# A change to a kernel

A Trainium2 kernel in raw Bass. Each change is traced through the code before it is run; then its result is given, and at the end why.

## The inputs

From the reference program:

~~~python
D_MODEL = 1024
BATCH = 1
SEQ = 256
DEPTH = 2
N_MEM = 256
MIX_HALF = D_MODEL // 2
A_HEADS = 4
A_HEAD_DIM = MIX_HALF // A_HEADS
DILATED_GROUPS = ((128, 1), (512, 4), (2048, 16))
PAD_MULTIPLE = 2048
RG_WIDTH = MIX_HALF
RG_BLOCKS = 4
RG_BLOCK_DIM = RG_WIDTH // RG_BLOCKS
RG_C = 8.0
CONV_WIDTH = 4
POOL_WINDOWS = (2, 4, 8, 16)
POOL_GROUP_DIM = D_MODEL // len(POOL_WINDOWS)
XA_HEADS = 4
XA_HEAD_DIM = D_MODEL // XA_HEADS
D_FF = 4 * D_MODEL
IN_COLS = 3 * MIX_HALF + 2 * RG_WIDTH
N_EVEN = (DEPTH + 1) // 2
N_ODD = DEPTH // 2
EPS = 1e-6
MEM_LEN = 256
HEAD_DIM = 64
N_CONV_GROUPS = 6
CONV_CH = N_CONV_GROUPS * HEAD_DIM
CONV_WIDTH_2 = 31
N_Q_HEADS = 6
N_KV_HEADS = 2
SWA_Q = N_Q_HEADS * HEAD_DIM
SWA_KV = N_KV_HEADS * HEAD_DIM
WINDOW = 128
BLOCK = 128
N_MEM_HEADS = 4
MEM_W = N_MEM_HEADS * HEAD_DIM
D_MIX = CONV_CH + SWA_Q + MEM_W
D_IN = 2 * CONV_CH + SWA_Q + 2 * SWA_KV + MEM_W
D_FF_2 = 2816
ROPE_THETA = 10000.0
_drawn_inputs = setup_inputs
def setup_inputs(seed=0):
    out = dict(first_inputs(seed))
    for name, value in second_inputs(seed + 1).items():
        if name != "x":
            out[name + "_2"] = value
    return out
def setup_inputs(seed=0):
    import zlib
    import numpy as np
    out = dict(_drawn_inputs(seed))
    spreads = {}
    factors = {'mem_norm_g': 8.0,
     'mix_norm_g': 4.711,
     'xattn_norm_g': 8.0,
     'ev_q_norm_g': 8.0,
     'ev_k_norm_g': 8.0,
     'ev_gate_a_b': 8.0,
     'ev_gate_x_b': 8.0,
     'xa_q_norm_g': 8.0,
     'xa_k_norm_g': 8.0,
     'ffn1_norm_2': 5.941,
     'mix_norm_2': 5.474,
     'conv_b_2': 3.491,
     'conv_ln_g_2': 18.051,
     'conv_ln_b_2': 21.975,
     'swa_q_norm_2': 8.0,
     'swa_k_norm_2': 8.0,
     'swa_sinks_2': 32.4,
     'mem_norm_2': 8.0,
     'mem_q_norm_2': 8.0,
     'mem_k_norm_2': 8.0,
     'ffn2_norm_2': 6.538}
    for name, (base, spread) in spreads.items():
        noise = np.random.default_rng([zlib.crc32(name.encode()), seed]).standard_normal(out[name].shape)
        drawn = base * np.exp(spread * noise) if base else spread * noise
        out[name] = __import__('jax').numpy.asarray(drawn.astype(out[name].dtype))
    for name, factor in factors.items():
        out[name] = (out[name] * factor).astype(out[name].dtype)
    return out
~~~

## The kernel

This version passes the check below. Parts that the changes do not touch are left out, as marked.

~~~python
from contextlib import ExitStack
import concourse.bass as bass
from concourse import mybir
import numpy as np
F32, F32R, BF16, I32 = mybir.dt.float32, mybir.dt.float32r, mybir.dt.bfloat16, mybir.dt.int32
ACT, ALU, AX = mybir.ActivationFunctionType, mybir.AluOpType, mybir.AxisListType
P = 128
S, D = 256, 1024
NT, KC = S // P, D // P
EPS = 1e-6
UNIT = 2048
SLOTS = 3
# ... lines 13 to 17 left out
    at, out = 0, {}
# ... lines 19 to 50 left out
    def mark(self, name, *key, n=1):
        signal = "vector_step" if name in VECTOR_STEPS else name
        sem = self.sem(signal)
        self.counts[signal] += n
        assert (name, key) not in self.values, (name, key)
        self.values[name, key] = self.counts[signal]
        return sem, n
    def landed(self, name, *key):
        return self.mark(name, *key, n=16)
    def at(self, name, *key):
        signal = "vector_step" if name in VECTOR_STEPS else name
        return self.sem(signal), self.known[name, key] if self.known else 1
class Buffers:
    def __init__(self, nc, ctx):
# ... lines 65 to 70 left out
        self.xT = sb("xT", [P, KC, 2, S], F32R)
# ... lines 72 to 104 left out
    def pair(self, bank):
        return self.ps[:, bank, :].rearrange("p (k n) -> p k n", k=2)
# ... lines 107 to 137 left out
    def k_rows(self, pair):
        return self.arena[:, 10 + pair, :].rearrange("p (t n) -> p t n", t=NT)
# ... lines 140 to 148 left out
L_FFA, L_CONV, L_QK, L_MQ, L_MK, L_MV, L_WO, L_FFB = 0, 33, 36, 38, 40, 41, 42, 46
# ... lines 150 to 159 left out
SWA, MEM = range(0, 6), range(6, 10)
class Window:
# ... lines 162 to 174 left out
    def scores(self, b, pair, t):
        n = P * self.tiles(pair, t)
        return b.ps[:, 2 * (pair % 2) + t, 0:2 * n].rearrange("p (s n) -> p s n", s=2)
    def tiles(self, pair, t):
        return t + 1 if pair < 3 else NT
    def column(self, pair, mm, t):
        return P * (2 * mm + t) - (P if pair < 3 and mm else 0)
    def width(self, pair):
        return 3 * P if pair < 3 else 4 * P
def window_rows(b, heads):
    if heads == SWA:
        at, dst = b.ps[:, 6:8, 0:390], b.arena[:, 9, 0:768]
    else:
        at, dst = b.ps[:, 4:6, 0:260], b.arena[:, 10, 512:1024]
# ... lines 189 to 194 left out
def tensor_program(nc, b, M):
    pe, ps, at, mark = nc.tensor, b.ps, M.at, M.mark
    ident = b.c("ident")
    def tile(out, u, j, src, k, first, last):
        s, cs = u % SLOTS, slice(j * P, j * P + P)
        pe.matmul(out, b.w_hi[:, s, cs], src[:, k, 0, :], start=first, stop=False)
        pe.matmul(out, b.w_lo[:, s, cs], src[:, k, 0, :], start=False, stop=False)
        return pe.matmul(out, b.w_hi[:, s, cs], src[:, k, 1, :], start=False, stop=last)
    def wide_tile(bank, u, j, src, k, first, last):
        s, cs = u % SLOTS, slice(j * P, j * P + P)
        hi, lo = b.w_hi[:, s, cs], b.w_lo[:, s, cs]
        if first:
            pe.matmul(ps[:, bank, :].rearrange("p (a n) -> p a n", a=2), hi, src[:, k, :, :], start=True, stop=False)
            return pe.matmul(ps[:, bank, 0:S], lo, src[:, k, 0, :], start=False, stop=last)
        pe.matmul(ps[:, bank, 0:S], lo, src[:, k, 0, :], start=False, stop=False)
        return pe.matmul(ps[:, bank, :].rearrange("p (a n) -> p a n", a=2), hi, src[:, k, :, :], start=False, stop=last)
    def up_unit(u, bank, of=None):
        pe.wait_ge(*at("lo", u))
        if of is None:
            for h in range(2):
                for k in range(KC):
                    last = wide_tile(bank + h, u, 2 * k + h, b.xT, k, k == 0, k == KC - 1)
        else:
            for k in range(KC):
                pe.wait_ge(*at("xlo", of, k))
                for h in range(2):
                    last = wide_tile(bank + h, u, 2 * k + h, b.xT, k, k == 0, k == KC - 1)
        last.then_inc(*mark("unit", u))
    def head_unit(u, bank, of=None):
        pe.wait_ge(*at("lo", u))
        out = b.pair(bank)
        for k in range(KC):
            if of is not None:
                pe.wait_ge(*at("xlo", of, k))
            for h in range(2):
                last = tile(out[:, h, :], u, 2 * k + h, b.xT, k, k == 0 and h == 0, k == KC - 1 and h == 1)
        last.then_inc(*mark("unit", u))
    def rows_part(u, out, t, src, ks, pitch, off, first, last_k):
        s, ts, n = u % SLOTS, slice(t * P, t * P + P), out.shape[-1]
        for j, k in enumerate(ks):
            cs = slice(off + j * pitch, off + j * pitch + n)
            h, l = src[:, k, 0, ts], src[:, k, 1, ts]
            pe.matmul(out, h, b.w_hi[:, s, cs], start=(first and j == 0), stop=False)
            pe.matmul(out, h, b.w_lo[:, s, cs], start=False, stop=False)
            last = pe.matmul(out, l, b.w_hi[:, s, cs], start=False, stop=(last_k and j == len(ks) - 1))
        return last
    def rows_units(u0, banks, src, halves, n, per_unit):
        for i, k in enumerate(range(0, KC, per_unit)):
            u, ks = u0 + i, list(range(k, k + per_unit))
            pe.wait_ge(*at("lo", u))
            for t in range(NT):
                for h in range(halves):
                    last = rows_part(u, ps[:, banks[t][h], 0:n], t, src, ks, halves * n, h * n, k == 0, k + per_unit == KC)
                if t == 0 and k + per_unit == KC:
                    last.then_inc(*mark("tile0", u))
            last.then_inc(*mark("unit", u))
    def value_unit(u, bank):
        pe.wait_ge(*at("lo", u))
# ... lines 253 to 273 stand in the diff
                    if bk < 3:
                        last.then_inc(*mark("xo", f, bk))
            last.then_inc(*mark("unit", u))
    def column_sums(name, src, bank, at_col=0):
        for t in range(NT):
            last = pe.matmul(ps[:, bank, at_col + t:at_col + t + 1], src[:, t * P:t * P + P], b.c("ones")[:, 0:1],
                             start=True, stop=True)
        last.then_inc(*mark("csum", name))
    def stream_sums(f, bank):
        pe.wait_ge(*(at("sqsum_x0") if f == "x0" else at("sqsum", f, KC - 1)))
        column_sums(f, b.acc(), bank)
    def memory_sums(tag, bank):
        pe.wait_ge(*at("sqsum_m", tag))
        column_sums(tag, b.acc_m(), bank)
    def spread(f, bank):
        pe.wait_ge(*at("diag", f))
        n = 2 if f == "ffn1_1" else 1
        pe.matmul(ps[:, bank, 0:n * S], b.c("ones"), b.ff[:, 2:2 + n, :].rearrange("p a n -> p (a n)"), start=True,
                  stop=True).then_inc(*mark("spread", f))
    def chunk_transposes(bank, rows, n):
        for j in range(n):
            last = pe.transpose(ps[:, bank, j * P:j * P + P], rows[:, j * P:(j + 1) * P], ident)
        return last
    def key_columns(l, pair, banks):
        tag = f"xk{l}{pair}"
        for t in range(NT):
            pe.wait_ge(*at("hrow", tag, t))
            chunk_transposes(banks[t], b.k_rows(pair)[:, t, :], 4).then_inc(*mark("ctr", tag, t))
    def scores(tag, i, hd, bank):
        masked = hd.get("neg") is not None
        if masked:
            pe.matmul(ps[:, bank, :], b.ident_b[:, :], hd["neg"], start=True, stop=False)
        for t in range(NT):
            for j, (q, k) in enumerate(zip(hd["q"], hd["k"])):
                last = pe.matmul(ps[:, bank, HALVES[t]], q[:, t * P:t * P + P], k, start=(j == 0 and not masked),
                                 stop=(j == len(hd["q"]) - 1 and (t == 1 or not masked)))
        last.then_inc(*mark("sc", tag, i))
    def turned(tag, i, bank):
        pb = b.pb(tag)[:, (i % 2) * 512:(i % 2) * 512 + 512].rearrange("p (t n) -> p t n", t=NT)
        pe.wait_ge(*at("pn", tag, i))
        for t in range(NT):
            for mm in range(NT):
                last = pe.transpose(ps[:, bank, mm * S + t * P:mm * S + t * P + P], pb[:, t, mm * P:mm * P + P], ident)
        last.then_inc(*mark("pt", tag, i))
    def product(tag, i, hd, bank):
        ptb = b.ptb(tag)[:, (i % 2) * 512:(i % 2) * 512 + 512]
        pe.wait_ge(*at("ptc", tag, i))
        for cc, (p0, p1, off) in enumerate(hd["place"]):
            for mm in range(NT):
                last = pe.matmul(ps[p0:p1, bank, off:off + S], hd["v"](mm, cc), ptb[:, mm * S:mm * S + S],
                                 start=(mm == 0), stop=(mm == NT - 1))
        last.then_inc(*mark("pv", tag, i))
    def feed_forward(f, u, gated, after_first, after_second, in_down=None):
        n = FF2_UPS if gated else FF1_UPS
# ... lines 328 to 349 left out
        for oc in range(KC):
# ... lines 351 to 353 left out
            for kc in range(per_out):
# ... lines 355 to 363 left out
                elif kc == per_out - 1:
# ... lines 365 to 369 left out
    def start_unit(u, bank):
        for k in range(KC):
# ... lines 372 to 374 left out
            for h in range(2):
                last = wide_tile(bank + h, u, 2 * k + h, b.xT, k, k == 0, k == KC - 1)
# ... lines 377 to 383 left out
    spread("x0", 4)
# ... lines 385 to 389 left out
    rows_units(U_QK, ((4, 5), (6, 7)), b.xT, 2, 512, 2)
    pe.wait_ge(*at("conv", 3))
# ... lines 392 to 400 left out
    rows_units(U_V, ((0,), (1,)), b.xT, 1, 512, 4)
# ... lines 402 to 409 left out
    def keys_pair(l, pair, banks):
        rows_units(U_KEYS[l][pair], ((banks[0],), (banks[1],)), b.memT, 1, 512, 4)
# ... lines 412 to 433 left out
        last = rows_part(u, ps[:, 6 + t, :], t, b.memT, [0, 1, 2, 3], 512, 0, True, False)
# ... lines 435 to 439 left out
        last = rows_part(u + 1, ps[:, 6 + t, :], t, b.memT, [4, 5, 6, 7], 512, 0, False, True)
# ... lines 441 to 450 left out
    def even_chunk(k):
        pe.wait_ge(*(at("ylo") if k < 4 else at("olo", "at0", 1 if k < 6 else 3)))
    out_projection(U_WO, "xat0", ((4, 5), (0, 1), (2, 3), (6, 7)), even_chunk)
# ... lines 454 to 457 left out
    def cross(l, f, out):
# ... lines 459 to 493 left out
        def chunk(k):
# ... lines 495 to 502 left out
            pe.wait_ge(*at("olo", tag, h))
        out_projection(U_O[l], out, ((0, 1), (2, 3), (4, 5), (6, 7)), chunk)
# ... lines 505 to 507 left out
    def spread_in_6(f):
        return lambda: spread(f, 6)
    feed_forward("mlp0", U_FF[0], False, sums_in_6("mlp0"), spread_in_6("mlp0"))
    pe.wait_ge(*at("lo", U_POOL))
    for g in range(4):
        for j in range(2):
            pe.wait_ge(*at("xlo", "mix1", 2 * g + j))
        for t in range(NT):
            s, ts, out = U_POOL % SLOTS, slice(t * P, t * P + P), ps[:, 2 * t + g // 2, HALVES[g % 2]]
            for j in range(2):
                h, l = b.xT[:, 2 * g + j, 0, ts], b.xT[:, 2 * g + j, 1, ts]
# ... lines 519 to 531 left out
        last = pe.matmul(ps[:, bank, off + P:off + S], b.slot2(6)[:, 1, kc * P:kc * P + P], am[:, 1, g, P:S],
                         start=False, stop=True)
# ... lines 534 to 550 left out
    for l in range(2):
        u0 = U_LAYER + PER_LAYER * l
        fa, mx, fb = f"ffn1_{l}", f"mix_{l}", f"ffn2_{l}"
# ... lines 554 to 567 left out
        spread(mx, 4)
        head_unit(u0 + L_CONV + 2, 2)
        rows_units(u0 + L_QK, ((5,), (6,)), b.xT, 1, 512, 4)
        pe.wait_ge(*at("factor", mx))
        rows_units(u0 + L_MQ, ((7,), (4,)), b.xT, 1, 384, 4)
# ... lines 573 to 580 left out
        pe.wait_ge(*at("scaled", f"conv{l}", 2))
# ... lines 582 to 605 left out
        def window_product(i):
            group, v = (SWA, W.v) if i < 3 else (MEM, W.mv)
# ... lines 608 to 628 left out
                pe.matmul(ps[:, 4, 0:S], b.tap_diagonal(j), yp[:, 2, j:j + S], start=(j == 0),
                          stop=(j == 30)).then_inc(*mark("tapmm", l, j))
        pe.wait_ge(*at("qkcol", l, 1))
        window_scores(0)
        window_scores(1)
        memory_tile(u0 + L_MV, 1, 6)
        third_channel(5)
        def memory_columns(name, rows):
            pe.wait_ge(*at("hrow", f"{name}{l}", 1))
            for t in range(NT):
                for j in range(2):
                    last = pe.transpose(ps[:, 5, (2 * t + j) * P:(2 * t + j + 1) * P], rows[:, t, j * P:(j + 1) * P], ident)
            last.then_inc(*mark("ctr", f"{name}{l}"))
        memory_columns("mk", W.mk_rows)
        def rows_turned(group):
            rows = window_rows(b, group)[1]
            pe.wait_ge(*at("orow", l, group.start))
            for k in range(len(group) // 2):
                bank = 2 if group == MEM else (6, 6, 7)[k]
                for t in range(NT):
                    last = pe.transpose(ps[:, bank, (k % 2) * S + t * P:(k % 2) * S + t * P + P], rows[:, t, k * P:k * P + P],
                                        ident)
            last.then_inc(*mark("otr", l, group.start))
        for i in range(5):
            window_turned(i)
            if i == 0:
                pe.wait_ge(*at("mkcol", l))
                memory_columns("mq", qr[:, :, 512:768])
                pe.wait_ge(*at("vcopy", tag, 1))
                pe.wait_ge(*at("mvcopy", l))
                pe.wait_ge(*at("hrow", f"mq{l}", 0))
            third_channel(5)
            if i == 3:
                pe.wait_ge(*at("third", l))
                pe.wait_ge(*at("mqcol", l))
            window_product(i)
            if i + 2 < 5:
                if i == 1:
                    pe.wait_ge(*at("mqcol", l))
                window_scores(i + 2)
            third_channel(4)
            if i == 3:
                rows_turned(SWA)
        def conv_sums():
            pe.wait_ge(*at("third", l))
            pe.wait_ge(*at("taps", l))
            for k in range(3):
                last = pe.matmul(ps[:, 3, 0:S], b.c("ones"), yc[:, k, :], start=(k == 0), stop=(k == 2))
            last.then_inc(*mark("chsum", l))
        def conv_variance():
            pe.wait_ge(*at("csq", l))
            for t in range(NT):
                for k in range(3):
                    last = pe.matmul(ps[:, 1, t:t + 1], lt[:, k, t * P:t * P + P], b.c("ones")[:, 0:1], start=(k == 0),
# ... lines 683 to 703 stand in the diff
def down_ends(gated):
    per_out = 2 * (FF2_UPS if gated else FF1_UPS)
    ends = {((i + 1) * per_out - 1) // 16: i for i in range(KC)}
    return [ends.get(d) for d in range(per_out // 2)]
def out_ready(M, f, u, gated, i):
    per_out = 2 * (FF2_UPS if gated else FF1_UPS)
    tiles = (i + 1) * per_out
    first = u + (2 * FF2_UPS if gated else FF1_UPS)
    return M.at("oc", f, i) if tiles % 16 else M.at("unit", first + tiles // 16 - 1)
def scalar_program(nc, b, M, d):
    act, ps, at, mark, landed = nc.scalar, b.ps, M.at, M.mark, M.landed
    done_units = [0]
    def highs(upto):
        while done_units[0] <= min(upto, N_UNITS - 1):
            u = done_units[0]
            s, w = u % SLOTS, width(u)
            act.wait_ge(*at("d_w%d" % s, u))
            if u >= SLOTS:
                act.wait_ge(*at("unit", u - SLOTS))
            act.activation(b.w_hi[:, s, 0:w], b.raw[:, s, 0:w], ACT.Copy).then_inc(*mark("hi", u))
            done_units[0] += 1
    def gain_of(f):
        return b.g1("g_joined") if f == "ffn1_1" else b.gain(f)
    def x_high(f, c):
        act.activation(b.xT[:, c, 0, :], b.x[:, c, :], ACT.Copy, scale=gain_of(f)[:, c:c + 1]).then_inc(*mark("xhi", f, c))
    def x_chunk(f, c):
        act.wait_ge(*at("xadd", f, c))
        if f == "out":
            if c >= 4:
                act.wait_ge(*at("sqsum", f, max(c - 4, 1)))
            act.activation(b.sq(c), b.x[:, c, :], ACT.Square).then_inc(*mark("sq", f, c))
            act.activation(b.tmp[:, c // 2, HALVES[c % 2]], b.x[:, c, :], ACT.Copy,
                           scale=b.gain("final_1")[:, c:c + 1]).then_inc(*mark("xg", c))
            return
        x_high(f, c)
        if f == "ffn1_1":
            if c >= 2:
                act.wait_ge(*at("sqsum", f, c - 2))
                act.wait_ge(*at("sqsum_j", c - 2))
            act.activation(b.ff[:, 2 + c % 2, :], b.x[:, c, :], ACT.Square).then_inc(*mark("sq", f, c))
            act.activation(b.ff[:, 4 + c % 2, :], b.x[:, c, :], ACT.Square,
                           scale=b.gain("final_0")[:, c:c + 1]).then_inc(*mark("sq_j", c))
            return
        if c >= 4:
            act.wait_ge(*at("sqsum", f, max(c - 4, 1)))
        act.activation(b.sq(c), b.x[:, c, :], ACT.Square).then_inc(*mark("sq", f, c))
    def x_pair(f, bk):
        act.wait_ge(*at("xadd", f, 2 * bk + 1))
        for c in (2 * bk, 2 * bk + 1):
            x_high(f, c)
        if bk >= 2:
            act.wait_ge(*at("sqsum", f, 2 * bk - 3))
        act.activation(b.sq_pair(bk), b.x[:, 2 * bk:2 * bk + 2, :], ACT.Square).then_inc(*mark("sq", f, 2 * bk + 1))
    def factor(f, bank):
        act.wait_ge(*at("spread", f))
        if f == "ffn1_1":
            act.activation(b.ff[:, 1, :], ps[:, bank, S:2 * S], ACT.Copy).then_inc(*mark("factor_j"))
        act.activation(b.factor(), ps[:, bank, 0:S], ACT.Copy).then_inc(*mark("factor", f))
    def second_half(u, tmp, bank, name, j, free=None):
# ... lines 763 to 765 left out
        act.activation(tmp, ps[:, bank:bank + 2, S:2 * S], ACT.Copy).then_inc(*mark("half", name, j))
# ... lines 767 to 787 left out
    def turned(tag, i, bank):
# ... lines 789 to 791 left out
        act.activation(b.ptb(tag)[:, (i % 2) * 512:(i % 2) * 512 + 512], ps[:, bank, :],
                       ACT.Copy).then_inc(*mark("ptc", tag, i))
    def head_high(tag, i, ks, bank, free):
        n = ks.stop - ks.start
        act.wait_ge(*at("unit", free))
        act.wait_ge(*at("pv", tag, i))
        act.activation(b.xT[:, ks, 0, :], ps[:, bank, 0:n * S].rearrange("p (k n) -> p k n", k=n),
                       ACT.Copy).then_inc(*mark("ohi", tag, i))
    def key_copies(tag, dst8, banks, pair):
        for t in range(NT):
            act.wait_ge(*at("ctr", tag, t))
            act.activation(dst8[:, 4 * pair:4 * pair + 4, t * P:t * P + P],
                           ps[:, banks[t], :].rearrange("p (k n) -> p k n", k=4), ACT.Copy).then_inc(*mark("kcol", tag, t))
    def value_copy(l, h, bank):
        act.wait_ge(*at("unit", U_VALUES[l][h]))
        act.wait_ge(*at("root", "mem1"))
        for t in range(NT):
            c = act.activation(b.vx()[:, t, 256 * h:256 * h + 256], ps[:, bank, HALVES[t]], ACT.Copy,
                               scale=b.stat[:, RM][:, t:t + 1])
        c.then_inc(*mark("vxcopy", l, h))
    def memory_high(tag, src, c):
        act.activation(b.memT[:, c, 0, :], src[:, c, :], ACT.Copy, scale=b.gain(tag)[:, c:c + 1]).then_inc(*mark("mhi", tag, c))
    def feed_forward(f, u, gated, nxt, spare=None):
        n = FF2_UPS if gated else FF1_UPS
        for j in range(n):
            if gated:
# ... lines 818 to 829 left out
                act.activation(b.hT[:, 2 * j:2 * j + 2, 0, :], b.hid(6), ACT.Copy).then_inc(*mark("hhi", f, j))
            else:
# ... lines 832 to 836 left out
                act.activation(b.hT[:, 2 * j:2 * j + 2, 0, :], b.hid(4 + j % 2), ACT.Copy).then_inc(*mark("hhi", f, j))
        for dn, oc in enumerate(down_ends(gated)):
            v = u + (2 * n if gated else n) + dn
            if oc is not None:
# ... lines 841 to 843 left out
                act.activation(b.ff[:, 0, :], ps[:, 4 + oc % 4, S:2 * S], ACT.Copy).then_inc(*mark("ohalf", f, oc))
# ... lines 845 to 859 left out
    for half in range(2):
# ... lines 861 to 865 left out
        act.activation(b.w_hi[:, 0, cs], b.raw[:, 0, cs], ACT.Copy).then_inc(*mark("hi_half", half))
# ... lines 867 to 917 left out
    for t in range(NT):
        act.activation(b.arena[:, 7, t * 512:t * 512 + 512], ps[:, t, :], ACT.Copy,
# ... lines 920 to 922 left out
    for t in range(NT):
        act.wait_ge(*at("ctr", "k", t))
        act.activation(b.quad(4)[:, :, t * P:t * P + P], ps[:, 6 + t, :].rearrange("p (k n) -> p k n", k=4),
                       ACT.Copy).then_inc(*mark("kcol", "k", t))
# ... lines 927 to 929 left out
    def key_squares(l, pair, banks):
        u = U_KEYS[l][pair]
        if pair:
            act.wait_ge(*at("hms", f"xk{l}0", 1))
        head_squares(f"xk{l}{pair}", [ps[:, banks[t], :] for t in range(NT)], [b.half(15, t) for t in range(NT)],
# ... lines 935 to 954 left out
    act.activation(b.xT[:, 0:4, 0, :], b.quad(8), ACT.Copy).then_inc(*mark("yhi"))
# ... lines 956 to 963 left out
    for bk in range(4):
        x_pair("xat0", bk)
    highs(U_WO + 6)
    def cross(l, out):
# ... lines 968 to 1003 left out
        for bk in range(4):
            x_pair(out, bk)
# ... lines 1006 to 1018 left out
    for t in range(NT):
        act.activation(b.slot2(6)[:, t, :].rearrange("p (a n) -> p a n", a=2), ps[:, 2 * t:2 * t + 2, :], ACT.Copy,
# ... lines 1021 to 1024 left out
    for bk in range(4):
        x_pair("xat1", bk)
# ... lines 1027 to 1057 left out
    for l in range(2):
        u0 = U_LAYER + PER_LAYER * l
        fa, mx, fb = f"ffn1_{l}", f"mix_{l}", f"ffn2_{l}"
# ... lines 1061 to 1069 left out
        act.wait_ge(*at("scaled", f"conv{l}", 2))
        act.activation(z6[:, 3:6, :], z6[:, 3:6, :], ACT.Sigmoid).then_inc(*mark("conv_sg", l))
        others = iter(range(31))
        def diagonals(n):
            act.wait_ge(*at("d_par", l))
            for _ in range(n):
# ... lines 1076 to 1080 left out
                act.activation(b.tap_diagonal(j), b.c("ident"), ACT.Copy,
# ... lines 1082 to 1090 left out
        for t, bank in enumerate((7, 4)):
            act.wait_ge(*at("tile0", u0 + L_MQ + 1) if t == 0 else at("unit", u0 + L_MQ + 1))
            act.activation(W.v[:, t, :, 0:64], ps[:, bank, 256:384].rearrange("p (h c) -> p h c", h=2), ACT.Copy,
# ... lines 1094 to 1098 left out
        def sides(dst, src, scale=1.0):
            for side in range(2):
                ss = slice(64 * side, 64 * side + 64)
                i = act.activation(dst[ss, side, :], src[ss, :], ACT.Copy, scale=scale if scale == 1.0 else scale[ss, :])
            return i
        for t in range(NT):
            ts = slice(t * P, t * P + P)
            act.wait_ge(*at("ctr", f"qk{l}", t))
            act.activation(W.q[:, :, ts], ps[:, 1 + t, 0:384].rearrange("p (k n) -> p k n", k=3), ACT.Copy)
# ... lines 1108 to 1116 left out
                src, n = W.scores(b, i, t), P * W.tiles(i, t)
                for side in range(2):
                    at0 = W_NM + WH * t + 2 * i + side
                    e = act.activation(W.p[i % 2][:, t, side, 0:n], src[:, side, :], ACT.Exp, bias=b.stat[:, at0:at0 + 1])
            e.then_inc(*mark("ex", tag, i))
        def turned_copy(i):
            act.wait_ge(*at("pt", tag, i))
            if i >= 2:
                act.wait_ge(*at("pv", tag, i - 2))
            n = W.width(i)
            act.activation(W.pt[i % 2][:, :, 0:n], ps[:, W.banks[i % 2], 0:n], ACT.Copy).then_inc(*mark("ptc", tag, i))
        def memory_keys():
            act.wait_ge(*at("ctr", f"mk{l}"))
            for t in range(NT):
                for j in range(2):
                    q = sides(W.mk[:, j, :, t * P:t * P + P], ps[:, 5, (2 * t + j) * P:(2 * t + j + 1) * P],
                              b.lp("mk_g")[:, j:j + 1])
            q.then_inc(*mark("mkcol", l))
        def memory_queries():
            act.wait_ge(*at("ctr", f"mq{l}"))
            act.wait_ge(*at("mq_gain", l))
            pv = ps[:, 5, :].rearrange("p (t k n) -> p k t n", t=NT, k=2)
            for j in range(2):
                q = act.activation(W.mq[:, j, :].rearrange("p (t n) -> p t n", t=NT), pv[:, j, :, :], ACT.Copy,
                                   scale=b.lp("mq_g")[:, j:j + 1])
            q.then_inc(*mark("mqcol", l))
        highs(u0 + L_MK + 3)
        soft(0)
        soft(1)
        act.wait_ge(*at("unit", u0 + L_MV))
        act.wait_ge(*at("root", f"mem2_{l}"))
        for t in range(NT):
            c = act.activation(W.mv[:, t, :, 0:64], ps[:, 6, HALVES[t]].rearrange("p (h c) -> p h c", h=4), ACT.Copy,
                               scale=b.stat[:, RM][:, t:t + 1])
        c.then_inc(*mark("mvcopy", l))
        memory_keys()
        for i in range(5):
            turned_copy(i)
            if i == 0:
                memory_queries()
            if i in (1, 2, 3):
                soft(i + 1)
            if i == 2:
                act.wait_ge(*at("sinkarg", l))
                sk = b.by_head(W_SINK, SWA)
                act.activation(sk, sk, ACT.Exp).then_inc(*mark("sinkexp", l))
            if i < 2:
                diagonals(8 + 4 * i)
            if i == 0:
                highs(u0 + L_MV + 3)
            if i == 2:
                diagonals(8)
                act.wait_ge(*at("tapmm", l, 30))
                act.activation(yc[:, 2, :], ps[:, 4, 0:S], ACT.Identity, bias=b.lp("conv_b")[:, 2:3]).then_inc(*mark("third", l))
        act.wait_ge(*at("otr", l, SWA.start))
        act.activation(b.xT[:, 0:2, 0, :], b.pair(6), ACT.Copy)
        act.activation(b.xT[:, 2, 0, :], ps[:, 7, 0:S], ACT.Copy).then_inc(*mark("ohi", tag, SWA.start))
        act.wait_ge(*at("centred", l))
        act.activation(lt, yc, ACT.Square).then_inc(*mark("csq", l))
        act.wait_ge(*at("otr", l, MEM.start))
        act.activation(b.xT[:, 3:5, 0, :], b.pair(2), ACT.Copy).then_inc(*mark("ohi", tag, MEM.start))
        highs(u0 + L_WO + 3)
        act.wait_ge(*at("cnormed", l))
        for k in range(3):
            sg = act.activation(lt[:, k, :], yc[:, k, :], ACT.Sigmoid, scale=b.lp("ln_g")[:, k:k + 1],
                                bias=b.lp("ln_b")[:, k:k + 1])
        sg.then_inc(*mark("csg", l))
        act.wait_ge(*at("conv_gate", l))
        act.activation(b.xT[:, 5:8, 0, :], ya, ACT.Copy).then_inc(*mark("ychi", l))
        highs(u0 + L_WO + 5)
        for bk in range(4):
            x_pair(fb, bk)
        highs(u0 + L_WO + 6)
        feed_forward(fb, u0 + L_FFB, True, "ffn1_1" if l == 0 else "out", memory_in_down(1) if l == 0 else None)
    for p in range(2):
        act.wait_ge(*at("done", 2 * p + 1))
        act.dma_start(d["out"][:, 2 * (2 * p + 1):2 * (2 * p + 1) + 2, :],
                      b.tmp[:, 4 + 2 * p + 1, :].rearrange("p (k n) -> p k n", k=2)).then_inc(*landed("d_out_b", p))
def vector_program(nc, b, M, d):
    dve, ps, at, mark = nc.vector, b.ps, M.at, M.mark
    done_units = [1]
    def lows(upto):
        while done_units[0] <= min(upto, N_UNITS - 1):
            u = done_units[0]
            done_units[0] += 1
            s, w = u % SLOTS, width(u)
            dve.wait_ge(*at("hi", u))
            dve.tensor_tensor(b.w_lo[:, s, 0:w], b.raw[:, s, 0:w], b.w_hi[:, s, 0:w].bitcast(F32),
                              ALU.subtract).then_inc(*mark("lo", u))
    def gain_of(f):
        return b.g1("g_joined") if f == "ffn1_1" else b.gain(f)
    def x_low(f, c):
        dve.wait_ge(*at("xhi", f, c))
        dve.scalar_tensor_tensor(b.xT[:, c, 1, :], b.x[:, c, :], gain_of(f)[:, c:c + 1], b.xT[:, c, 0, :].bitcast(F32),
                                 ALU.mult, ALU.subtract).then_inc(*mark("xlo", f, c))
    def x_pairs(f, u0):
        def add(bk):
            dve.wait_ge(*(at("xo", f, bk) if bk < 3 else at("unit", u0 + 3)))
            xs = b.x[:, 2 * bk:2 * bk + 2, :]
            dve.tensor_tensor(xs, b.pair(4 + bk), xs, ALU.add).then_inc(*mark("xadd", f, 2 * bk + 1))
        def low(bk):
            x_low(f, 2 * bk)
            x_low(f, 2 * bk + 1)
        add(0)
        add(1)
        low(0)
        add(2)
        low(1)
        add(3)
        low(2)
        low(3)
    def mean(f, bank):
        dve.wait_ge(*at("csum", f))
        dve.tensor_scalar(b.stat[:, EM], ps[:, bank, 0:2], EPS / D, EPS * EPS, ALU.mult, ALU.add).then_inc(*mark("em", f))
        dve.tensor_scalar(b.stat[:, MS], ps[:, bank, 0:2], 1.0 / D, EPS, ALU.mult, ALU.add).then_inc(*mark("ms", f))
    def memory_mean(tag, bank):
        dve.wait_ge(*at("csum", tag))
        dve.tensor_scalar(b.stat[:, EMM], ps[:, bank, 0:2], EPS / D, EPS * EPS, ALU.mult, ALU.add)
# ... lines 1235 to 1287 left out
    def key_rows(l, pair, banks):
        head_norms(f"xk{l}{pair}", [b.k_rows(pair)[:, t, :] for t in range(NT)], [ps[:, banks[t], :] for t in range(NT)],
                   [b.half(15, t) for t in range(NT)], 2, 256, 32 + 4 * pair, EMM, ("ms_m", "mem1"))
# ... lines 1291 to 1321 left out
    def head_low(tag, i, ks, bank):
        n = ks.stop - ks.start
        dve.wait_ge(*at("ohi", tag, i))
        dve.tensor_tensor(b.xT[:, ks, 1, :], ps[:, bank, 0:n * S].rearrange("p (k n) -> p k n", k=n),
                          b.xT[:, ks, 0, :].bitcast(F32), ALU.subtract).then_inc(*mark("olo", tag, i))
    def feed_forward(f, u, gated, nxt, spare=None, in_up=None):
# ... lines 1328 to 1372 left out
        for dn, oc in enumerate(down_ends(gated)):
# ... lines 1374 to 1424 left out
    def even_conv(ch):
# ... lines 1426 to 1428 left out
        for j in range(1, 4):
# ... lines 1430 to 1432 left out
            i.then_inc(*(mark("conv", ch) if j == 3 else mark("conv_tap", ch, j)))
# ... lines 1434 to 1457 left out
    for l, (q, k, w) in enumerate((("ev_q", "ev_k", P), ("xq0", "xk0", 256), ("xq1", "xk1", 256))):
# ... lines 1459 to 1516 left out
    dve.tensor_tensor(b.xT[:, 0:4, 1, :], b.quad(8), b.xT[:, 0:4, 0, :].bitcast(F32), ALU.subtract).then_inc(*mark("ylo"))
# ... lines 1518 to 1635 left out
    for l in range(2):
        u0 = U_LAYER + PER_LAYER * l
        fa, mx, fb = f"ffn1_{l}", f"mix_{l}", f"ffn2_{l}"
# ... lines 1639 to 1655 left out
        def conv_scaled(j):
            dve.wait_ge(*at("factor", mx))
            dve.wait_ge(*at("unit", u0 + L_CONV + j))
            dve.tensor_tensor(z6[:, 2 * j:2 * j + 2, :], b.pair(j), wide_factor(2),
                              ALU.mult).then_inc(*mark("scaled", f"conv{l}", j))
# ... lines 1661 to 1671 left out
        def run_taps(n):
            for _ in range(n):
                j, ch = next(taps, (None, None))
                if j is None:
                    return
                if j == 0:
                    dve.wait_ge(*at("glu", l))
                    i = dve.tensor_scalar(yc[:, ch, :], yp[:, ch, 0:S], cw[:, ch:ch + 1], b.lp("conv_b")[:, ch:ch + 1],
                                          ALU.mult, ALU.add)
                else:
                    dve.wait_ge(*at("tap", l, j - 1, ch))
                    i = dve.scalar_tensor_tensor(yc[:, ch, :], yp[:, ch, j:j + S], cw[:, 3 * j + ch:3 * j + ch + 1],
                                                 yc[:, ch, :], ALU.mult, ALU.add)
                i.then_inc(*(mark("taps", l) if (j, ch) == (30, 1) else mark("tap", l, j, ch)))
        run_taps(4)
        lows(u0 + L_QK + 3)
        run_taps(4)
# ... lines 1689 to 1707 left out
        dve.tensor_tensor(x2, x2, r1, ALU.add).then_inc(*mark("rot", l))
        lows(u0 + L_MQ + 3)
        head_norms(f"mq{l}", [qr[:, t, 512:768] for t in range(NT)], [ps[:, bank, 0:256] for bank in (7, 4)],
                   [b.arena[:, 14, 512 + 256 * t:768 + 256 * t] for t in range(NT)], 4, 64, 32, EM, ("em", mx))
        tag = f"sw{l}"
        head_norms(f"mk{l}", [W.mk_rows[:, t, :] for t in range(NT)], [ps[:, 5, HALVES[t]] for t in range(NT)],
                   [W.mk_junk[:, t, :] for t in range(NT)], 4, 64, 64, EMM, ("ms_m", f"mem2_{l}"))
        def soft(i):
            nm = b.by_head(W_NM, range(2 * i, 2 * i + 2))
            dve.wait_ge(*at("sc", tag, i))
            for t in range(NT):
                m = dve.tensor_reduce(nm[:, t, :], W.scores(b, i, t), AX.X, ALU.max, negate=True)
            if i < 3:
                m.then_inc(*mark("rowmax", tag, i))
                dve.wait_ge(*at("neg_sink", l))
                dve.wait_ge(*at("rowmax", tag, i))
                sink = b.stat[:, W_NSINK + 2 * i:W_NSINK + 2 * i + 2].unsqueeze(1).broadcast_to([P, NT, 2])
                m = dve.tensor_tensor(nm, nm, sink, ALU.min)
            m.then_inc(*mark("mx", tag, i))
        soft(0)
        soft(1)
        def sink_arguments():
            dve.wait_ge(*at("mx", tag, 2))
            dve.tensor_tensor(b.by_head(W_SINK, SWA), b.by_head(W_NM, SWA), b.lp("sinks").unsqueeze(1).broadcast_to([P, NT, 6]),
                              ALU.add).then_inc(*mark("sinkarg", l))
        def normalized_rows(group):
            den, n = b.by_head(W_DEN, group), len(group)
            src, dst = window_rows(b, group)
            sums = src[:, :, :, 64]
            dve.wait_ge(*at("pv", tag, group[-1] // 2))
            if group == SWA:
                dve.wait_ge(*at("sinkexp", l))
                dve.tensor_tensor(den, sums, b.by_head(W_SINK, SWA), ALU.add).then_inc(*mark("den", tag, 0))
                dve.wait_ge(*at("den", tag, 0))
            dve.reciprocal(den, den if group == SWA else sums).then_inc(*mark("rden", tag, group.start))
            dve.wait_ge(*at("rden", tag, group.start))
            for t in range(NT):
                o = dve.tensor_tensor(dst[:, t, :].rearrange("p (h c) -> p h c", h=n), src[:, t, :, 0:64],
                                      den[:, t, :].unsqueeze(2).broadcast_to([P, n, 64]), ALU.mult)
            o.then_inc(*mark("orow", l, group.start))
        def row_lows(group):
            dve.wait_ge(*at("ohi", tag, group.start))
            parts = ((slice(3, 5), b.pair(2)),) if group == MEM else ((slice(0, 2), b.pair(6)), (slice(2, 3), ps[:, 7:8, 0:S]))
            for ks, src in parts:
                o = dve.tensor_tensor(b.xT[:, ks, 1, :], src, b.xT[:, ks, 0, :].bitcast(F32), ALU.subtract)
            o.then_inc(*mark("olo", tag, group.start))
        lows(u0 + L_MQ + 4)
        run_taps(9)
        soft(2)
        run_taps(3)
        lows(u0 + L_MK + 3)
        sink_arguments()
        soft(3)
        run_taps(8)
        soft(4)
        lows(u0 + L_MV + 3)
        normalized_rows(SWA)
        run_taps(62)
        row_lows(SWA)
        dve.wait_ge(*at("chsum", l))
        dve.scalar_tensor_tensor(yc, ps[:, 3, 0:S].unsqueeze(1).broadcast_to([P, 3, S]), -1.0 / 384, yc, ALU.mult,
                                 ALU.add).then_inc(*mark("centred", l))
        normalized_rows(MEM)
        dve.wait_ge(*at("csum", f"conv{l}"))
        dve.tensor_scalar(b.stat[:, W_VAR], ps[:, 1, 0:2], 1.0 / 384, EPS, ALU.mult, ALU.add).then_inc(*mark("cms", l))
        row_lows(MEM)
        dve.wait_ge(*at("root", f"conv{l}"))
        for t in range(NT):
            g = dve.tensor_scalar(b.ff[:, 2, t * P:t * P + P], b.c("ident"), b.stat[:, W_VAR][:, t:t + 1], None, ALU.mult)
        g.then_inc(*mark("diag", f"conv{l}"))
        dve.wait_ge(*at("spread", f"conv{l}"))
        dve.tensor_tensor(yc, yc, ps[:, 1, 0:S].unsqueeze(1).broadcast_to([P, 3, S]), ALU.mult).then_inc(*mark("cnormed", l))
        dve.wait_ge(*at("cnormed", l))
        for k in range(3):
            g = dve.tensor_scalar(ya[:, k, :], yc[:, k, :], b.lp("ln_g")[:, k:k + 1], b.lp("ln_b")[:, k:k + 1],
                                  ALU.mult, ALU.add)
        g.then_inc(*mark("caffine", l))
        dve.wait_ge(*at("caffine", l))
        dve.wait_ge(*at("csg", l))
        dve.tensor_tensor(ya, ya, lt, ALU.mult).then_inc(*mark("conv_gate", l))
        dve.wait_ge(*at("ychi", l))
        dve.tensor_tensor(b.xT[:, 5:8, 1, :], ya, b.xT[:, 5:8, 0, :].bitcast(F32),
                          ALU.subtract).then_inc(*mark("yclo", l))
        lows(u0 + L_WO + 3)
        lows(u0 + L_WO + 4)
        x_pairs(fb, u0 + L_WO)
        lows(u0 + L_WO + 6)
        feed_forward(fb, u0 + L_FFB, True, "ffn1_1" if l == 0 else "out", memory_in_down(1) if l == 0 else None)
    mean("out", 0)
    diagonal("out")
    dve.wait_ge(*at("spread", "out"))
    for p in range(4):
        dve.wait_ge(*at("xg", 2 * p + 1))
        dve.tensor_tensor(b.hid(4 + p), b.hid(p), ps[:, 0, 0:S].unsqueeze(1).broadcast_to([P, 2, S]),
                          ALU.mult).then_inc(*mark("done", p))
def gpsimd_program(nc, b, M):
    pool, at, mark = nc.gpsimd, M.at, M.mark
    def power(dst, src, n, done):
        pool.tensor_tensor(dst, src, b.mhalf[:, 0:n], ALU.pow).then_inc(*done)
    def root(f):
        pool.wait_ge(*at("ms", f))
        power(b.stat[:, RX], b.stat[:, MS], 2, mark("root", f))
    def memory_root(tag):
        pool.wait_ge(*at("ms_m", tag))
        power(b.stat[:, RM], b.stat[:, MM], 2, mark("root", tag))
    def head_roots(tag, col, heads):
        for t in range(NT):
            pool.wait_ge(*at("hms", tag, t))
            ss = b.stat[:, col + t * heads:col + (t + 1) * heads]
            power(ss, ss, heads, mark("hroot", tag, t))
    def key_roots(l, pair):
        head_roots(f"xk{l}{pair}", 32 + 4 * pair, 2)
    def query_roots(l):
        for h in range(4):
            pool.wait_ge(*at("qms", l, h))
            ss = b.stat[:, HEADS + 2 * h:HEADS + 2 * h + 2]
            power(ss, ss, 2, mark("qroot", l, h))
    def square_sums(f, pairs):
        for c in range(1, KC):
            pool.wait_ge(*at("sq", f, c | 1 if pairs else c))
            if c == 1 and not pairs:
                pool.wait_ge(*at("sq", f, 0))
            if c > 1:
# ... lines 1831 to 1871 left out
    pool.wait_ge(*at("conv", 3))
# ... lines 1873 to 1885 left out
    for l in range(2):
        fa, mx, fb = f"ffn1_{l}", f"mix_{l}", f"ffn2_{l}"
# ... lines 1888 to 1911 left out
        power(b.stat[:, W_VAR], b.stat[:, W_VAR], 2, mark("root", f"conv{l}"))
        square_sums(fb, True)
        root(fb)
# ... lines 1915 to 1917 left out
    sp, at, landed = nc.sync, M.at, M.landed
# ... lines 1919 to 1963 left out
def _layout(i):
# ... lines 1965 to 1977 left out
    order = [0, 3, 1, 4, 2, 5]
    for l in range(2):
        w = i["w_in_2"][l]
        q = w[:, 768:1152].reshape(D, 6, 64)[:, order].reshape(D, 384)
# ... lines 1982 to 1984 left out
        wo = np.concatenate([wo[384:768].reshape(6, 64, D)[order].reshape(384, D), wo[768:], wo[0:384]], 0)
# ... lines 1986 to 2013 left out
    for l in range(2):
# ... lines 2015 to 2019 left out
        put(d, LAYER, "sinks", i["swa_sinks_2"][l][order])
# ... lines 2021 to 2038 left out
    for g, w in enumerate((2, 4, 8, 16)):
# ... lines 2040 to 2063 left out
~~~

## The check

Each version is built for the chip and then run in the instruction-level simulator with its race detector on. The run must end, and the outputs must be finite and agree with the reference within bounds. A version can fail by a data race, a semaphore race, a deadlock, NaN or inf, wrong values, a read of memory that it has not written, or a refusal by the build. The simulator fills memory that was never written with NaN and refuses most reads of bytes that still belong to an earlier tile. The race detector takes semaphore waits and drains, with what follows from them, as order. Queue order serves between TensorE's matmuls and transposes, except in the row-tile case below; on another engine it does not order a compute instruction's write after an earlier compute instruction's read, whatever the distance. It also counts as data races, when nothing orders them, two engines on one PSUM bank and 32-partition quadrant, reads included; two matmuls from different row tiles of one tiling mode into one bank and quadrant; and two Pool instructions in which different Q7 cores both read or both write the same 16 partitions, the cores being counted from each operand's start partition. A wait on an engine's compute instruction covers its earlier compute instructions. Most reads of SBUF or PSUM bytes last written under another tensor's name are refused, padding included.

## Change 1, to the kernel above

~~~diff
--- before.py
+++ after.py
@@ -253,21 +253,24 @@
         for t in range(NT):
             last = rows_part(u, ps[:, bank, HALVES[t]], t, b.memT, list(range(KC)), S, 0, t == 0, t == 1)
         last.then_inc(*mark("unit", u))
-    def out_projection(u0, f, order, wait_chunk, wait_bank=None, first_banks=range(4)):
+    def out_projection(u0, f, order, wait_chunk, before=None, first_banks=range(4)):
         for i, ks in enumerate(order):
             u = u0 + i
             pe.wait_ge(*at("lo", u))
-            for k in ks:
-                wait_chunk(k)
-            for bk in range(4) if i else first_banks:
-                out = b.pair(4 + bk)
-                if i == 0 and wait_bank:
-                    wait_bank(bk)
-                if i < 3:
-                    for j, k in enumerate(ks):
+            if i < 3:
+                for j, k in enumerate(ks):
+                    wait_chunk(k)
+                    for bk in first_banks if i + j == 0 else range(4):
+                        out = b.pair(4 + bk)
+                        if before:
+                            before(k, bk)
                         for h in range(2):
-                            last = tile(out[:, h, :], u, 8 * j + 2 * bk + h, b.xT, k, i == 0 and j == 0 and h == 0, False)
-                else:
+                            last = tile(out[:, h, :], u, 8 * j + 2 * bk + h, b.xT, k, i + j + h == 0, False)
+            else:
+                for k in ks:
+                    wait_chunk(k)
+                for bk in range(4):
+                    out = b.pair(4 + bk)
                     for h in range(2):
                         for j, k in enumerate(ks):
                             last = tile(out[:, h, :], u, 8 * j + 2 * bk + h, b.xT, k, False, j == 1 and h == 1)
@@ -683,21 +686,20 @@
                                      stop=(k == 2))
             last.then_inc(*mark("csum", f"conv{l}"))
         def chunk(k):
-            if k == 0:
-                conv_sums()
-                pe.wait_ge(*at("olo", tag, 0))
-            elif k == 2:
-                spread(f"conv{l}", 1)
-            elif k == 3:
-                pe.wait_ge(*at("olo", tag, 6))
+            if k in (0, 3):
+                pe.wait_ge(*at("olo", tag, 2 * k))
             elif k == 5:
                 pe.wait_ge(*at("yclo", l))
-        def bank_free(bk):
-            if bk == 0:
+        def before(k, bk):
+            if (k, bk) == (0, 0):
                 rows_turned(MEM)
-            if bk == 1:
+            if (k, bk) == (3, 0):
+                conv_sums()
+            if (k, bk) == (4, 0):
                 conv_variance()
-        out_projection(u0 + L_WO, fb, ((0, 1), (2, 3), (4, 5), (6, 7)), chunk, bank_free, (2, 3, 0, 1))
+            if (k, bk) == (4, 3):
+                spread(f"conv{l}", 1)
+        out_projection(u0 + L_WO, fb, ((0, 1), (2, 3), (4, 5), (6, 7)), chunk, before, (2, 3, 0, 1))
         feed_forward(fb, u0 + L_FFB, True, sums_in_6(fb), spread_in_6(fb), memory_2(1) if l == 0 else None)
     stream_sums("out", 0)
     spread("out", 0)
~~~

### Trace

1. The diff, hunk by hunk.
 - Hunk 1, `out_projection`: the parameter `wait_bank` becomes `before(k, bk)`. For `i < 3` the loop nest becomes k outer, bank inner; `wait_chunk(k)` runs per k; the start flag is `i + j + h == 0`. The `else` unit (i == 3) keeps its tile order. Banks 4 to 7, `b.xT`, weight slots `u % SLOTS`.
 - Hunk 2, `chunk(k)`: drops `conv_sums()` at k == 0 and `spread` at k == 2; keeps the waits on `olo` for 0 and for 6, and on `yclo`.
 - Hunk 2, `before`: `rows_turned(MEM)` at (0,0), `conv_sums()` at (3,0), `conv_variance()` at (4,0), `spread(conv)` at (4,3). Semaphores behind `orow`, `otr`, `chsum`, `csum`, `csq`, `diag`, `spread`. PSUM banks 2, 3 and 1.

2. Start flags. Are all four output banks cleared exactly once? First trip, i=0, j=0, k=0: `first_banks` is (2,3,0,1), so banks 6, 7, 4, 5 each get h=0 with `i + j + h == 0` True, and h=1 with False. The h=0 start clears bits across the whole 2 KiB bank, and h=1 then overwrites its clear columns. Middle trip, i=0, j=1, k=1: `i + j == 1`, all banks, start False. i=1, j=0: the sum is 1, False. Last trip, i=3: the flag is literally False, and stop falls on j == 1, h == 1. Tile columns `8 * j + 2 * bk + h` run from 0 to 15, 16 x 128 = 2048 = UNIT. The arithmetic closes.

3. Other callers of `out_projection`. They pass only four positional arguments, for example `out_projection(U_WO, "xat0", ((4, 5), (0, 1), (2, 3), (6, 7)), even_chunk)`; there `before` is None and `first_banks` is `range(4)`. `even_chunk` is called for k=4 and then, one k later, for k=5, each wait still ahead of the tiles that read that chunk. For `cross`, the order (0,1),(2,3),(4,5),(6,7) likewise puts `chunk(k)` ahead of k's tiles. Its body is partly left out, so nothing more is claimed about it.

4. The PE stream in layer l = 0, from the window loop on. After `for i in range(5)` with `rows_turned(SWA)` at i == 3, `out_projection` begins with u = u0 + L_WO:
 - wait `lo`, u.
 - `chunk(0)`: wait `olo`, tag, 2*0 = 0.
 - bk=2: `before(0,2)` does nothing; tiles into bank 6. bk=3: tiles into bank 7.
 - bk=0: `before(0,0)` calls `rows_turned(MEM)`, whose first line is `pe.wait_ge(*at("orow", l, group.start))`, that is `orow`, 0, 6.
 - Only long after this, at k=3, would `conv_sums()` run.

5. Can the first wait, `olo` with key 0, be met without `conv_sums`? It comes from DVE `row_lows(SWA)`, which waits on `ohi` of SWA.start; ACT marks that after `otr`, SWA.start, and PE already issued `rows_turned(SWA)` in the window loop. On DVE, `normalized_rows(SWA)`, `run_taps(62)` and `row_lows(SWA)` all stand ahead of any `chsum` wait. So PE gets past `chunk(0)`. The writes into banks 6 and 7 follow DVE's last read of them in `row_lows(SWA)`, and ACT's `ohi` reads before that. That is ordered.

6. Now who increments `orow` with key 6? DVE `normalized_rows(MEM)`, through `o.then_inc(*mark("orow", l, group.start))`. The DVE stream near it reads:
 - `row_lows(SWA)`
 - `dve.wait_ge(*at("chsum", l))`
 - the subtraction that marks `centred`
 - `normalized_rows(MEM)`
 
 So DVE reaches `normalized_rows(MEM)` only after its wait on `chsum` is met. The waits sit in one DVE instruction stream, and the Trainium skill states that VectorE's queue is strict FIFO; a later instruction does not pass a wait ahead of it.

7. Who increments `chsum`? `last.then_inc(*mark("chsum", l))` inside `conv_sums`, on PE. Where is it called after the change? The removed line `conv_sums()` under `k == 0` was its place; the new place is `if (k, bk) == (3, 0)`. Any second call would hit `assert (name, key) not in self.values` for the key `l`, so exactly one call exists per layer. At (3,0) it stands behind `rows_turned(MEM)` at (0,0) in the PE stream.

8. Could the wait on `orow` be met by another increment? If `orow` is in VECTOR_STEPS, its semaphore is `vector_step`, and its value counts every earlier DVE step, `centred` included if that shares the signal; the value for key 6 is reached only by its own mark. If it has its own semaphore, layer 0 has one increment for SWA, giving 1, and MEM needs 2. The lines that list VECTOR_STEPS are left out, but both cases leave the wait unmet until `normalized_rows(MEM)` executes.

9. Could PE run `conv_sums` ahead? The skill's PE page allows only LDWEIGHTS to be pulled ahead of matmuls; the matmuls stay in program order. The `wait_ge` holds the stream, and the waits of `conv_sums` on `third` and `taps` come behind it. So PE holds at `orow` 6, which needs DVE past `chsum`, which needs PE past `orow` 6. This is a cycle of two. ACT joins it: `act.wait_ge(*at("centred", l))` stands ahead of `otr` for MEM.

10. The remaining place, briefly. `chunk(3)` waits on `olo`, 6 before `before(3, 0)` issues `conv_sums`. DVE `row_lows(MEM)` follows both the `chsum` wait and `dve.wait_ge(*at("csum", f"conv{l}"))`, and `csum` now comes from `conv_variance()` at (4,0). Even without step 9, PE at k=3 would wait for an increment that needs its own work from (3,0) and (4,0). This is a second cycle of the same kind.

11. Does anything fail earlier? Before the cycle, in this call of `out_projection` only the tiles into banks 6 and 7 are new in place, and step 5 orders them. No dtype, shape or allocation changes, so no build refusal shows. The cycle depends on no timing: on every schedule, layer 0 of the second stack should stop with PE at `orow`, DVE at `chsum` and ACT at `centred`. The forecast is a deadlock.

Verdict before the run: it deadlocks (chance of passing: 2 in 100).

### Result

The version deadlocked.

~~~text
DeadlockException: Deadlock detected!
simulate(): machine quiescent with 56 timeline(s) still parked — deadlock:
  core 0 I-12727: parked on SemWait { wait: SyncWait { sync_type: semaphore, id: 229, ant_name: Some("orow"), wait_mode: sem_ge_imm, wait_value: Some(2), wait_reg: None }, receive_overhead_ns: 29 }
  core 0 I-12744: pa
~~~

## Trying a fix

Steps 6 to 9 found it: the message's `orow` wait for 2 is PE's layer-0 wait in `rows_turned(MEM)`. Step 10's second cycle, through `csum`, is closed in the same patch. The message breaks off at I-12744.

~~~diff
--- before.py
+++ after.py
@@ -693,8 +693,7 @@
         def before(k, bk):
             if (k, bk) == (0, 0):
+                conv_sums()
                 rows_turned(MEM)
-            if (k, bk) == (3, 0):
-                conv_sums()
-            if (k, bk) == (4, 0):
+            if (k, bk) == (2, 0):
                 conv_variance()
             if (k, bk) == (4, 3):
~~~

`chsum` now precedes PE's wait on `orow`, and `csum` precedes the wait on `olo` 6 at k=3. `csq` needs only `centred`, and the spread at (4, 3) still precedes the wait on `yclo` at k=5. Banks 3, 2 and 1 keep their order of use, and banks 4 and 5 still start after `orow`. The risk left is a hazard in left-out lines that the deadlock hid, which seems small. Chance of passing: 91 in 100.

The patched version passed the check.

The pass confirms that no wait cycle is left and that the new order meets the check; the patched version was not run on a chip. The patch cures the fault. It gives up most of the delay that the change gave `conv_sums()` and part of that of `conv_variance()`. "`csq` needs only `centred`" leaves out `otr` of SWA, ahead of it on ACT. Reordering DVE and ACT instead is a possible other repair.

## Why change 1 failed

The deciding rule comes from the code: each engine runs its own stream, and a wait holds what follows it. The Trainium skill's hang guide names an unsatisfiable set of semaphore waits as a cause of hangs. Before the change, `conv_sums()` at `k == 0` and `conv_variance()` at `bk == 1` stood ahead of the PE waits that depend on them. A chip would hang as well (not run).

The trace in hindsight. The forecast of a deadlock was right. Step 4 calls the `orow` wait the first line of `rows_turned`, where it is the first instruction, behind the line `rows = window_rows(b, group)[1]`; nothing rests on that. Steps 6 and 7 decided it. Step 8 left open whether `orow` shares `vector_step`, because that list is left out; the message settles it with a semaphore named `orow` and the value computed there for the separate case. Step 9 says that ACT joins the cycle; ACT is held by it at `centred`, but neither wait of the cycle needs anything further from ACT. Step 10 mattered for the repair: moving `conv_sums()` alone would have left `conv_variance()` at `(4, 0)`, behind the wait at `chunk(3)`, so the patched version moves it to `(2, 0)`. The DVE and ACT positions in step 11 rest on the code, since the message as printed shows in full only the wait on `orow` and names no engine.

To carry over. When a change moves work that signals a semaphore later in one engine's stream, list every wait it now stands behind, and follow each to its producer on the other engines to see whether that producer waits for the moved signal.
